# A change to a kernel

A Trainium2 kernel in Tile. Each change is traced through the code before it is run; then its result is given, and at the end why.

## The inputs

From the reference program:

~~~python
D_MODEL = 1024
BATCH = 1
SEQ = 256
DEPTH = 2
GRID_W = 64
CTX_LEN = 256
N_MIXERS = 2
N_LRU_LAYERS = (DEPTH + N_MIXERS - 1) // N_MIXERS
N_ATTN_LAYERS = DEPTH // N_MIXERS
D_RNN = D_MODEL
N_LRU_BLOCKS = 8
LRU_BLOCK = D_RNN // N_LRU_BLOCKS
CONV_W = 4
LRU_C = 8.0
HEAD_DIM = 64
N_HEADS = D_MODEL // HEAD_DIM
N_KV_HEADS = 4
KV_GROUP = N_HEADS // N_KV_HEADS
ROPE_THETA = 10000.0
Q_BLOCK = 128
N_EXPERTS = 16
N_EXPERT_GROUPS = 4
EXPERTS_PER_GROUP = N_EXPERTS // N_EXPERT_GROUPS
TOP_K = 2
EXPERT_FF = 512
N_MOD = 6
EPS = 1e-6
kernel_name = "hybrid_rglru_gqa_grouped_moe_dit"
~~~

The reference program's inputs, by name, type and shape:

~~~text
x: float32 [1, 256, 1024]
c: float32 [1, 1024]
ctx: float32 [1, 256, 1024]
c_ctx: float32 [1024]
ada_w: float32 [2, 1024, 6144]
ada_b: float32 [2, 6144]
norm_mix_w: float32 [2, 1024]
norm_ffn_w: float32 [2, 1024]
lru_in_w: float32 [1, 1024, 2048]
lru_conv_w: float32 [1, 4, 1024]
lru_conv_b: float32 [1, 1024]
lru_gate_a_w: float32 [1, 2, 8, 128, 128]
lru_gate_a_b: float32 [1, 2, 1024]
lru_gate_x_w: float32 [1, 2, 8, 128, 128]
lru_gate_x_b: float32 [1, 2, 1024]
lru_lambda: float32 [1, 2, 1024]
lru_out_w: float32 [1, 1024, 1024]
attn_qkv_w: float32 [1, 1024, 1536]
attn_q_norm_w: float32 [1, 64]
attn_k_norm_w: float32 [1, 64]
attn_o_w: float32 [1, 1024, 1024]
router_w: float32 [1024, 16]
router_b: float32 [16]
moe_w1: float32 [2, 16, 1024, 512]
moe_w3: float32 [2, 16, 1024, 512]
moe_w2: float32 [2, 16, 512, 1024]
~~~

## The kernel

This version passes the check below. Parts that the changes do not touch are left out, as marked.

~~~python
from contextlib import ExitStack
import concourse.bass as bass
import concourse.tile as tile
from concourse import mybir
from concourse._compat import with_exitstack
F32 = mybir.dt.float32
BF16 = mybir.dt.bfloat16
I32 = mybir.dt.int32
AF = mybir.ActivationFunctionType
ALU = mybir.AluOpType
AX = mybir.AxisListType
ET = mybir.EngineType
D = 1024
NK = 8
E = 16
FF = 512
EPS = 1e-6
NW = 7
FAR = 8192
FILL0, FILL1, FILL2 = range(0, 4), range(4, 10), range(10, 12)
C_ID, C_LT, C_IO, C_D2, C_D4 = 0, 128, 256, 512, 640
C_COS, C_SIN = 768, 896
C_LM = 1024
C_P = 1040
C_J = 1041
C_CG = 1044
C_N = 1108
@with_exitstack
def hybrid_kernel(ctx: ExitStack, tc: tile.TileContext, x, c, ctxt, c_ctx, ada_w, ada_b, norm_mix_w, norm_ffn_w,
# ... lines 30 to 33 left out
    PSUM = bass.MemoryType.PSUM
    cp = ctx.enter_context(tc.tile_pool(name="const", bufs=1))
    wp = ctx.enter_context(tc.tile_pool(name="weights", bufs=NW))
    ps = ctx.enter_context(tc.tile_pool(name="psum", bufs=8, space=PSUM))
    dp = ctx.enter_context(tc.tile_pool(name="dram", bufs=1, space=bass.MemoryType.DRAM))
    def bank(name="bank"):
        return ps.tile([128, 512], F32, tag="bank", name=name)
    def show(name, ap):
        if dbg is not None and name in dbg:
            nc.gpsimd.dma_start(dbg[name], ap)
    jobs = []
    live = {}
    state = {"sent": 0}
    counts, wanted = {}, {}
    def kview(w, n0, n1):
        return w[:, n0:n1].rearrange("(k p) f -> p k f", p=128)
    def add_job(key, parts):
        jobs.append((key, parts))
    def send():
# ... lines 53 to 56 left out
        t = wp.tile([128, 4096], F32, tag="w", name="w")
# ... lines 58 to 63 left out
        for lo, hi, src in parts:
# ... lines 65 to 69 left out
        live[key] = t
    def take(key):
        return live[key]
    def done(key):
        live.pop(key)
        send()
    def ada_job(i, n):
        add_job(("ada", i, n), [(0, 4096, kview(ada_w[i], n * 512, n * 512 + 512))])
# ... lines 78 to 92 left out
    def moe_jobs(i):
        for e in range(E):
            add_job(("w1", i, e), [(0, 4096, kview(moe_w1[i][e], 0, FF))])
            add_job(("w3", i, e), [(0, 4096, kview(moe_w3[i][e], 0, FF))])
            add_job(("w2", i, e), [(0, 4096, moe_w2[i][e].rearrange("(k p) f -> p k f", p=128))])
# ... lines 98 to 109 left out
    cst = cp.tile([128, C_N], F32, name="cst")
    nc.scalar.dma_start(cst, cf)
    ident = cst[:, C_ID:C_ID + 128]
    init = ExitStack()
    ip = init.enter_context(tc.tile_pool(name="init", bufs=1))
    crow = ip.tile([16, 128], F32, name="crow")
    nc.scalar.dma_start(crow[0:8, :], c_ctx.rearrange("(k p) -> k p", p=128))
    nc.scalar.dma_start(crow[8:16, :], c[0].rearrange("(k p) -> k p", p=128))
    xr = cp.tile([128, 4, D], F32, name="xr")
# ... lines 119 to 122 left out
    v1 = ip.tile([128, 128], F32, name="v1")
    v2 = ip.tile([128, 128], F32, name="v2")
    nc.gpsimd.memset(v2, 0.0)
    def rows(t, at, src):
        n = src.shape[0]
        nc.scalar.dma_start(t[at:at + n, :], src)
# ... lines 129 to 136 left out
    rw = cp.tile([128, NK, E], F32, name="rw")
    nc.scalar.dma_start(rw, router_w.rearrange("(k p) e -> p k e", p=128))
    rb = cp.tile([128, E], F32, name="rb")
    nc.scalar.dma_start(rb, router_b.unsqueeze(0).to_broadcast([128, E]))
    qkw = cp.tile([128, 2, 64], F32, name="qkw")
    nc.scalar.dma_start(qkw[:, 0, :], attn_q_norm_w.to_broadcast([128, 64]))
    nc.scalar.dma_start(qkw[:, 1, :], attn_k_norm_w.to_broadcast([128, 64]))
    eps = cp.tile([128, 1], F32, name="eps")
# ... lines 145 to 147 left out
    st = cp.tile([128, NK, 32], F32, name="st")
# ... lines 149 to 154 left out
    vt = cp.tile([128, 256], F32, name="vt")
# ... lines 156 to 160 left out
    lt_b = cp.tile([128, 128], BF16, name="lt_b")
    nc.vector.tensor_copy(lt_b, cst[:, C_LT:C_LT + 128])
    io_b = cp.tile([128, 256], BF16, name="io_b")
    nc.vector.tensor_copy(io_b, cst[:, C_IO:C_IO + 256])
    dup_b = cp.tile([128, 256], BF16, name="dup_b")
    nc.vector.tensor_copy(dup_b, cst[:, C_D2:C_D2 + 256])
    ones_b = cp.tile([128, 128], BF16, name="ones_b")
    nc.vector.memset(ones_b, 1.0)
    adT = [cp.tile([128, 48, 2], F32, name=f"adT{i}") for i in range(2)]
    adx = ctx.enter_context(tc.tile_pool(name="adx", bufs=2))
    def ada(i, n):
        w = take(("ada", i, n)).rearrange("p (k f) -> p k f", k=NK)
        pa = bank()
        for r in range(2):
            for g in range(4):
                nc.tensor.matmul(pa[32 * g:32 * g + 32, :], st[:, 4 * r + g, :], w[:, 4 * r + g, :],
                                 start=r == 0, stop=r == 1, skip_group_check=True, tile_position=(0, 32 * g))
        done(("ada", i, n))
        ra = adx.tile([128, 512], F32, tag="ra", name="ra")
        nc.scalar.activation(ra, pa, AF.Copy)
        pb = bank()
        for q in range(4):
            nc.tensor.transpose(pb[:, q * 128:(q + 1) * 128], ra[:, q * 128:(q + 1) * 128], ident)
        rs = adx.tile([128, 4, 2], F32, tag="rs", name="rs")
        nc.vector.tensor_reduce(rs, pb.rearrange("p (q g j) -> p q j g", q=4, g=4)[:, :, 0:2, :], AX.X, ALU.add)
        nc.vector.tensor_add(adT[i][:, 4 * n:4 * n + 4, :], rs,
                             adab[:, i * 48 + 4 * n:i * 48 + 4 * n + 4].unsqueeze(2).to_broadcast([128, 4, 2]))
    SH_M, SC_M, G_M, SH_F, SC_F, G_F = range(6)
    def vec(i, m):
        return adT[i][:, m * 8:m * 8 + 8, :]
    def scale_vec(i, m, gain0, name):
        t = cp.tile([128, NK, 2], F32, name=name)
        g = vt[:, gain0 + i * 8:gain0 + i * 8 + 8].unsqueeze(2).to_broadcast([128, NK, 2])
        nc.vector.scalar_tensor_tensor(t, vec(i, m), 1.0, g, ALU.add, ALU.mult)
        return t
    def spread(dst, v, j):
        for h in range(2):
            pb = bank()
            for k in range(4):
                nc.tensor.matmul(pb[:, k * 128:(k + 1) * 128], v[:, 4 * h + k, j:j + 1].to_broadcast([128, 128]),
                                 ident, start=True, stop=True)
            nc.scalar.activation(dst[:, h * 512:(h + 1) * 512], pb, AF.Copy)
    def rstds(pool, srcs, junk):
        n = len(srcs)
        ss = pool.tile([128, 4], F32, tag="ss", name="ss")
        for a, s in enumerate(srcs):
            nc.scalar.activation(junk, s, AF.Square, accum_out=ss[:, a:a + 1])
        nc.scalar.activation(ss[:, 0:n], ss[:, 0:n], AF.Sqrt, bias=eps, scale=1.0 / D)
        rr = pool.tile([128, 4], F32, tag="rr", name="rr")
        nc.vector.reciprocal(rr[:, 0:n], ss[:, 0:n])
        return rr
    def mixer_in(pool, i, hT):
        junk = pool.tile([128, D], F32, tag="junk", name="junk", bufs=1)
        rr = rstds(pool, [xr[:, a, :] for a in range(4)], junk)
        A = scale_vec(i, SC_M, 96, f"am{i}")
        B = vec(i, SH_M)
        for j in range(2):
            xn = pool.tile([128, 2, D], F32, tag="xn", name="xn")
# ... lines 219 to 229 left out
    class Router:
        def __init__(self, i, chunks, pool):
            self.i, self.chunks, self.pool = i, chunks, pool
            C = len(chunks)
            self.conds = sorted({a // 2 for a in chunks})
            self.hr = dp.tile([128 * C, D], F32, name=f"hr{i}")
            self.yr = dp.tile([256 * C, D], F32, name=f"yr{i}")
            self.lg = cp.tile([128, C, E], F32, name=f"lg{i}")
            self.gm, self.ab, self.bb = {}, {}, {}
            for j in self.conds:
                self.gm[j] = pool.tile([128, D], F32, name=f"gm{j}", bufs=1)
                self.ab[j] = pool.tile([128, D], F32, name=f"ab{j}", bufs=1)
                self.bb[j] = pool.tile([128, D], F32, name=f"bb{j}", bufs=1)
        def spreads(self):
            A = scale_vec(self.i, SC_F, 112, f"af{self.i}")
            for j in self.conds:
                spread(self.gm[j], vec(self.i, G_M), j)
                spread(self.ab[j], A, j)
                spread(self.bb[j], vec(self.i, SH_F), j)
        def residual(self, n, half, pb):
            a = self.chunks[n]
            sl = slice(half * 512, half * 512 + 512)
            t = self.pool.tile([128, 512], F32, tag="rt", name="rt")
            nc.vector.tensor_mul(t, pb, self.gm[a // 2][:, sl])
            nc.vector.tensor_add(xr[:, a, sl], xr[:, a, sl], t)
        def norm(self, n):
            q, a = self.pool, self.chunks[n]
            ss = q.tile([128, 1], F32, tag="ss", name="ss")
            junk = q.tile([128, D], BF16, tag="junk", name="junk", bufs=1)
# ... lines 259 to 261 left out
            h = q.tile([128, D], F32, tag="h", name="h")
# ... lines 263 to 268 left out
        def turn(self, n):
            h = self.h
            self.hT = hT = self.pool.tile([128, D], F32, tag="hT", name="hT", bufs=1)
            for s in range(2):
                pb = bank()
                for k in range(4):
                    kk = 4 * s + k
                    nc.tensor.transpose(pb[:, k * 128:(k + 1) * 128], h[:, kk * 128:(kk + 1) * 128], ident)
                if s == 0:
                    nc.scalar.activation(hT[:, 0:512], pb, AF.Copy)
                else:
                    nc.vector.tensor_copy(hT[:, 512:1024], pb)
        def logits(self, n):
            pl = bank()
            for k in range(NK):
                nc.tensor.matmul(pl[:, 0:E], self.hT[:, k * 128:(k + 1) * 128], rw[:, k, :], start=k == 0, stop=k == NK - 1)
            nc.vector.tensor_add(self.lg[:, n, :], pl[:, 0:E], rb)
    def project_out(R, src, key):
        w = [take((key, s)).rearrange("p (k f) -> p k f", k=4) for s in range(2)]
        C = len(R.chunks)
        for n in range(C + 1):
            for half in range(2):
                if n < C:
                    pb = bank()
                    for k in range(NK):
                        nc.tensor.matmul(pb, src[:, k, n * 128:(n + 1) * 128], w[k // 4][:, k % 4, half * 512:half * 512 + 512],
                                         start=k == 0, stop=k == NK - 1)
                if n > 0:
                    (R.turn, R.logits)[half](n - 1)
                if n < C:
                    R.residual(n, half, pb)
            if n < C:
                R.norm(n)
            if n == C - 1:
                done((key, 0))
                done((key, 1))
    for n in range(4):
        ada(0, n)
    k8 = cp.tile([128, 16], F32, name="k8")
    k8n = cp.tile([128, 16], F32, name="k8n")
    k4 = cp.tile([128, 16], F32, name="k4")
    sw = cp.tile([128, 4, 16], F32, name="sw")
    def lambda_terms():
        nl, w, s, s2 = (sw[:, a, :] for a in range(4))
# ... lines 313 to 330 left out
    with tc.tile_pool(name="big0", bufs=1) as bp:
        hctx = ExitStack()
        hp = hctx.enter_context(tc.tile_pool(name="h0", bufs=1))
        hT = hp.tile([128, NK, 512], F32, name="hT")
        yT = bp.tile([128, NK, 512], F32, name="yT")
        with tc.tile_pool(name="n0", bufs=2) as n0:
            mixer_in(n0, 0, hT)
        show("hT0", hT)
        with tc.tile_pool(name="m0", bufs=1) as mp:
            upad = [mp.tile([128, 2, 260], F32, name=f"upad{a}") for a in range(2)]
            for a in range(2):
                nc.gpsimd.memset(upad[a], 0.0)
            def front(b):
# ... lines 344 to 352 left out
                uc = mp.tile([128, 512], F32, tag="uc", name="uc", bufs=2)
# ... lines 354 to 359 left out
            def gate_mm(b, uc):
                g = take("gates").rearrange("p (m d n e) -> p m d n e", m=2, d=2, n=8)
                r = {}
                for m in range(2):
                    for d in range(2):
                        pg = bank()
                        nc.tensor.matmul(pg, g[:, m, d, b, :], uc, start=True, stop=True)
                        t = mp.tile([128, 512], F32, tag=f"g{m}{d}", name=f"g{m}{d}")
# ... lines 368 to 373 left out
            def back(b, uc, r, pg):
                e = {}
                for d in range(2):
                    col = d * 8 + b
                    e[d] = mp.tile([128, 512], F32, tag=f"e{d}", name=f"e{d}")
                    nc.scalar.activation(e[d], r[0, d], AF.Exp, scale=k8n[:, col:col + 1])
                    nc.scalar.activation(r[0, d], r[0, d], AF.Tanh, scale=k4[:, col:col + 1])
                gl = mp.tile([128, 512], F32, tag="gl", name="gl")
# ... lines 382 to 385 left out
                for d in range(2):
# ... lines 387 to 389 left out
                    h = mp.tile([128, 512], F32, tag=f"h{d}", name=f"h{d}")
# ... lines 391 to 400 left out
            def gelu_mm(b):
                w = take(("ing", b // 4)).rearrange("p (k f) -> p k f", k=NK)
                cs = slice((b % 4) * 128, (b % 4) * 128 + 128)
                pg = bank()
                for k in range(NK):
                    nc.tensor.matmul(pg, w[:, k, cs], hT[:, k, :], start=k == 0, stop=k == NK - 1)
                if b % 4 == 3:
                    done(("ing", b // 4))
                return pg
# ... lines 410 to 422 left out
        with tc.tile_pool(name="o0", bufs=2) as op:
# ... lines 424 to 429 left out
    def moe(R, filler):
        with ExitStack() as ctx2:
            moe_(R, ctx2.enter_context(tc.tile_pool(name=f"route{R.i}", bufs=1)), filler)
    def moe_(R, rp, filler):
        i, chunks, conds, hr, yr, lg = R.i, R.chunks, R.conds, R.hr, R.yr, R.lg
        C = len(chunks)
        T = 128 * C
        gf = {j: rp.tile([128, D], F32, name=f"gf{j}") for j in conds}
        with tc.tile_pool(name=f"r{i}", bufs=1) as q:
            filler()
            for j in conds:
                spread(gf[j], vec(i, G_F), j)
            def small(shape, name, dt=F32):
                return q.tile(shape, dt, name=name, bufs=1)
# ... lines 444 to 490 left out
            cn = rp.tile([128, E], I32, name="cn")
# ... lines 492 to 495 left out
            ps1 = rp.tile([128, C * E], F32, name="ps1")
# ... lines 497 to 502 left out
            V = rp.tile([128, C, E, 6], BF16, name="V")
# ... lines 504 to 512 left out
        ps1v = ps1.rearrange("p (c e) -> p c e", c=C)
        work = ExitStack()
        wk = work.enter_context(tc.tile_pool(name=f"moe{i}", bufs=2))
        def lists(es, b0, nb, pool, tag):
            ne = len(es)
            pr = bank()
            for x, e in enumerate(es):
                ohs = []
                for n in range(C):
                    oh = wk.tile([128, 256], BF16, tag="oh", name="oh", bufs=C + 1)
                    if b0 == 0:
                        nc.vector.tensor_scalar(oh[:, 0:128 * nb], io_b[:, 0:128 * nb], ps1v[:, n, e:e + 1], None, ALU.is_equal)
                    else:
                        nc.vector.tensor_scalar(oh[:, 0:128 * nb], io_b[:, 0:128 * nb], 128.0 * b0, ps1v[:, n, e:e + 1],
                                                ALU.add, ALU.is_equal)
                    ohs.append(oh)
                for b in range(nb):
                    at = (b * ne + x) * 6
                    for n in range(C):
                        nc.tensor.matmul(pr[:, at:at + 6], ohs[n][:, b * 128:(b + 1) * 128], V[:, n, e, :],
                                         start=n == 0, stop=n == C - 1)
            m = nb * ne
            w = m * 6
            r1 = wk.tile([128, w], BF16, tag=f"r1{tag}", name="r1", bufs=1)
            nc.vector.tensor_copy(r1, pr[:, 0:w])
            p2 = bank()
            for v in range(2):
                nc.tensor.matmul(p2[:, v * w:(v + 1) * w], dup_b[:, v * 128:(v + 1) * 128], r1, start=True, stop=True)
            r = wk.tile([128, 3, m, 6], F32, tag=f"r{tag}", name="r", bufs=1)
            nc.vector.tensor_copy(r[:, 0].rearrange("p e c -> p (e c)"), r1)
            gi = pool.tile([128, m], I32, tag=f"gi{tag}", name="gi")
            f = wk.tile([128, 3, m], F32, tag=f"f{tag}", name="f", bufs=1)
            nc.vector.scalar_tensor_tensor(f[:, 0], r[:, 0, :, 1], 128.0, r[:, 0, :, 0], ALU.mult, ALU.add)
            nc.vector.tensor_scalar(gi, f[:, 0], float(FAR), None, ALU.add)
            nc.vector.tensor_copy(r[:, 1:3].rearrange("p v e c -> p (v e c)"), p2[:, 0:2 * w])
            yi = pool.tile([128, 3, m], I32, tag=f"yi{tag}", name="yi")
            nc.vector.scalar_tensor_tensor(f, r[:, :, :, 2], 128.0, r[:, :, :, 0], ALU.mult, ALU.add)
            for v in range(3):
                nc.vector.tensor_scalar(yi[:, v], f[:, v], float(1 << v), cst[:, C_J + v:C_J + v + 1], ALU.mult, ALU.add)
            gt = pool.tile([128, 3, m], F32, tag=f"gt{tag}", name="gt")
            nc.vector.tensor_add(gt, r[:, :, :, 5], r[:, :, :, 4])
            nc.vector.tensor_add(gt, gt, r[:, :, :, 3])
            return {(e, b0 + b): (gi[:, b * ne + x:b * ne + x + 1], yi[:, :, b * ne + x:b * ne + x + 1],
                                  gt[:, :, b * ne + x:b * ne + x + 1]) for x, e in enumerate(es) for b in range(nb)}
        NX = 3
        xg = [wk.tile([128, D], F32, name=f"xg{a}", bufs=1) for a in range(NX)]
        xh = wk.tile([128, D], F32, name="xh", bufs=1)
        for t in xg + [xh]:
            nc.gpsimd.memset(t, 0.0)
        def gather(dst, idx, rows=128):
            nc.gpsimd.indirect_dma_start(out=dst[0:rows, :], out_offset=None, in_=hr[:, :],
                                         in_offset=bass.IndirectOffsetOnAxis(ap=idx[0:rows, :], axis=0),
                                         bounds_check=T - 1, oob_is_err=False)
        def turn(src, tag, bufs=2):
            hT = wk.tile([128, NK, 128], F32, tag=tag, name="hTe", bufs=bufs)
            for s in range(2):
                pb = bank()
                for k in range(4):
                    kk = 4 * s + k
                    nc.tensor.transpose(pb[:, k * 128:(k + 1) * 128], src[:, kk * 128:(kk + 1) * 128], ident)
                dst = hT[:, 4 * s:4 * s + 4, :].rearrange("p k t -> p (k t)")
                if s == 0:
                    nc.vector.tensor_copy(dst, pb)
                else:
                    nc.scalar.activation(dst, pb, AF.Copy)
            return hT
        def up(v, hT, W1, W3, s):
            G = 1 << v
            Tn = 128 // G
            fg = FF // G
            p1, p3 = bank(), bank()
            for pw, W in ((p1, W1), (p3, W3)):
                for k in range(NK):
                    for g in range(G):
                        nc.tensor.matmul(pw[g * Tn:(g + 1) * Tn, 0:fg], hT[:, k, 0:Tn], W[:, k, g * fg:(g + 1) * fg],
                                         start=k == 0, stop=k == NK - 1, skip_group_check=True)
            nc.scalar.activation(s[:, 0:fg], p1[:, 0:fg], AF.Silu)
            nc.vector.tensor_mul(s[:, 0:fg], s[:, 0:fg], p3[:, 0:fg])
        def down(v, s, W2, gt, yi):
            G = 1 << v
            Tn = 128 // G
            fg = FF // G
            nq = 4 // G
            pa = bank()
            aT = wk.tile([128, 512], F32, tag="aT", name="aT")
            for q in range(nq):
                nc.tensor.transpose(pa[:, q * 128:(q + 1) * 128], s[:, q * 128:(q + 1) * 128], ident)
            if nq > 1:
                hf = fg // 2
                nc.vector.tensor_copy(aT[:, 0:hf], pa[:, 0:hf])
                nc.scalar.activation(aT[:, hf:fg], pa[:, hf:fg], AF.Copy)
            else:
                nc.vector.tensor_copy(aT[:, 0:fg], pa[:, 0:fg])
            y = wk.tile([128, D], F32, tag="y", name="y")
            dg = D // G
            order = sorted(range(4), key=lambda f: (f % nq, f))
            for h in range(2 if G == 1 else 1):
                py = bank()
                wd = min(dg, 512)
                for z, f in enumerate(order):
                    g, q = divmod(f, nq)
                    for j in range(G):
                        nc.tensor.matmul(py[j * Tn:(j + 1) * Tn, 0:wd], aT[:, q * 128 + g * Tn:q * 128 + (g + 1) * Tn],
                                         W2[:, f, j * dg + h * 512:j * dg + h * 512 + wd],
                                         start=z == 0, stop=z == 3, skip_group_check=True)
                nc.scalar.activation(y[:, h * 512:h * 512 + wd], py[:, 0:wd], AF.Copy, scale=gt[:, v, :])
            nc.gpsimd.indirect_dma_start(out=yr[:, :].rearrange("r (g f) -> (r g) f", g=G),
                                         out_offset=bass.IndirectOffsetOnAxis(ap=yi[:, v, :], axis=0),
                                         in_=y[:, 0:dg], in_offset=None, bounds_check=2 * T * G - 1, oob_is_err=False)
        def pick(n, base, fn, vs=(0, 1, 2)):
            if len(vs) == 1:
                fn(vs[0])
                return
            with tc.If(n > base + (64 >> vs[0])) as cmp:
                fn(vs[0])
            with cmp.Else():
                pick(n, base, fn, vs[1:])
        main = [ET.PE, ET.Activation, ET.DVE, ET.Pool]
        info, nreg, npool = {}, {}, {}
        def fetch(e):
            npool[e] = nc.values_load(cn[0:1, e:e + 1], engines=[ET.Pool], min_val=0, max_val=T)
            with tc.If(npool[e] > 0):
                pick(npool[e], 0, lambda v: gather(xg[e % NX], info[e, 0][0], 128 >> v))
        def fetch_next(e):
            with tc.If(npool[e] > 128):
                gather(xh, info[e, 1][0])
        groups = {0: [0, 1], 2: [2, 3, 4, 5], 6: [6, 7, 8, 9, 10], 11: [11, 12, 13, 14, 15]}
        info.update(lists(groups[0], 0, 2, rp, "g0"))
        fetch(0)
        fetch(1)
        fetch_next(0)
        hTs = {0: turn(xg[0], "hTe")}
        for e in range(E):
            if e + 2 < E:
                if e + 2 in groups:
                    info.update(lists(groups[e + 2], 0, 2, rp, f"g{e + 2}"))
                fetch(e + 2)
            W1, W3, W2 = [take((w, i, e)).rearrange("p (k f) -> p k f", k=n) for w, n in (("w1", 8), ("w3", 8), ("w2", 4))]
            n = nc.values_load(cn[0:1, e:e + 1], engines=main, min_val=0, max_val=T)
            hT = hTs.pop(e)
            s = wk.tile([128, FF], F32, tag="s", name="s")
            s1 = wk.tile([128, FF], F32, tag="s1", name="s1", bufs=1)
            def rest(b):
                with tc.If(n > 128 * b):
                    one = lists([e], b, 1, wk, "x")[e, b]
                    gather(xh, one[0])
                    hT2 = turn(xh, "hTx", 1)
                    s2 = wk.tile([128, FF], F32, tag="s2", name="s2", bufs=1)
                    up(0, hT2, W1, W3, s2)
                    down(0, s2, W2, one[2], one[1])
                    if b + 1 < C:
                        rest(b + 1)
            with tc.If(n > 0):
                pick(n, 0, lambda v: up(v, hT, W1, W3, s))
                with tc.If(n > 128):
                    hT1 = turn(xh, "hTx", 1)
                    pick(n, 128, lambda v: up(v, hT1, W1, W3, s1))
                    if C > 2:
                        rest(2)
            if e + 1 < E:
                fetch_next(e + 1)
            done(("w1", i, e))
            done(("w3", i, e))
            if e + 1 < E:
                hTs[e + 1] = turn(xg[(e + 1) % NX], "hTe")
            with tc.If(n > 0):
                pick(n, 0, lambda v: down(v, s, W2, info[e, 0][2], info[e, 0][1]))
                with tc.If(n > 128):
                    pick(n, 128, lambda v: down(v, s1, W2, info[e, 1][2], info[e, 1][1]))
            if e + 1 < E:
                done(("w2", i, e))
        work.close()
        with tc.tile_pool(name=f"fin{i}", bufs=2) as q:
            for n, a in enumerate(chunks):
                yy = q.tile([128, 2, D], F32, tag="yy", name="yy")
# ... lines 688 to 699 left out
    with ExitStack() as hctx:
        hp = hctx.enter_context(tc.tile_pool(name="h1", bufs=1))
        hT = hp.tile([128, NK, 512], F32, name="hT1")
        bctx = ExitStack()
        bp = bctx.enter_context(tc.tile_pool(name="big1", bufs=1))
        kT = bp.tile([128, 4, 512], F32, name="kT")
        vv = bp.tile([128, 4, 256], F32, name="vv")
        qT = bp.tile([128, 8, 256], F32, name="qT")
        with tc.tile_pool(name="n1", bufs=2) as n1:
            mixer_in(n1, 1, hT)
        with ExitStack() as actx:
            ap = actx.enter_context(tc.tile_pool(name="a1", bufs=2))
            rope = ap.tile([128, 2, 2, 2, 64], F32, name="rope", bufs=1)
# ... lines 713 to 721 left out
            def project(key, chunk_list):
                w = take(key).rearrange("p (k f) -> p k f", k=NK)
                res = []
                for a in chunk_list:
                    pb = bank()
                    for k in range(NK):
                        nc.tensor.matmul(pb, hT[:, k, a * 128:(a + 1) * 128], w[:, k, :], start=k == 0, stop=k == NK - 1)
                    res.append(pb)
                done(key)
                return res
            def head_rstd(pbs, nh):
                n = len(pbs)
                ss = ap.tile([128, n, nh], F32, tag=f"hs{nh}", name="hss", bufs=1)
                for a, pb in enumerate(pbs):
                    sq = ap.tile([128, 512], F32, tag="sq", name="sq")
                    nc.scalar.activation(sq[:, 0:nh * 64], pb[:, 0:nh * 64], AF.Square)
                    nc.vector.tensor_reduce(ss[:, a, :], sq[:, 0:nh * 64].rearrange("p (h f) -> p h f", f=64), AX.X, ALU.add)
                nc.scalar.activation(ss, ss, AF.Sqrt, bias=eps, scale=1.0 / 64)
                nc.vector.reciprocal(ss, ss)
                return ss
            def rotate(dst, qn, m, n, nh):
                co = rope[:, m, n, 0, :].unsqueeze(1).to_broadcast([128, nh, 64])
                nc.vector.tensor_mul(dst, qn, co)
                dv = qn.rearrange("p h (a t f) -> p h a t f", a=2, t=2)
                sv = rope[:, m, n, 1, :].rearrange("p (a t f) -> p a t f", a=2, t=2)
                tmp = ap.tile([128, 512], F32, tag="rtmp", name="rtmp")
                tv = tmp[:, 0:nh * 64].rearrange("p (h a t f) -> p h a t f", a=2, t=2, f=16)
                for t in range(2):
                    for a2 in range(2):
                        nc.vector.tensor_mul(tv[:, :, a2, t, :], dv[:, :, a2, 1 - t, :],
                                             sv[:, a2, t, :].unsqueeze(1).to_broadcast([128, nh, 16]))
                nc.vector.tensor_add(dst, dst, tmp[:, 0:nh * 64].rearrange("p (h f) -> p h f", f=64))
            def keys(kvs):
                rs = head_rstd(kvs, 4)
                for a in range(4):
                    nc.scalar.activation(vv[:, a, :], kvs[a][:, 256:512], AF.Copy)
                    kn = ap.tile([128, 4, 64], F32, tag="kn", name="kn")
                    nc.vector.tensor_mul(kn, kvs[a][:, 0:256].rearrange("p (h f) -> p h f", f=64),
                                         rs[:, a, :].unsqueeze(2).to_broadcast([128, 4, 64]))
                    kd = ap.tile([128, 4, 2, 64], F32, tag="kd", name="kd")
# ... lines 762 to 770 left out
            def queries(half, qs):
                rs = head_rstd(qs, 8)
                for n in range(2):
                    qn = ap.tile([128, 8, 64], F32, tag="qn", name="qn")
                    nc.vector.tensor_mul(qn, qs[n].rearrange("p (h f) -> p h f", f=64),
                                         rs[:, n, :].unsqueeze(2).to_broadcast([128, 8, 64]))
                    qq = ap.tile([128, 8, 64], F32, tag="qq", name="qq")
# ... lines 778 to 792 left out
        with tc.tile_pool(name="a2", bufs=2) as ap:
            oT = hT[:, :, 0:256]
            pT, pes = {}, {}
            def score(pr, u, n):
# ... lines 797 to 800 left out
                mx = ap.tile([128, 2], F32, tag="mx", name="mx", bufs=4)
                nc.vector.tensor_reduce(mx[:, 0:1], sb, AX.X, ALU.max)
                nc.vector.tensor_scalar(mx[:, 0:1], mx[:, 0:1], -0.125, None, ALU.mult)
                pe = ap.tile([128, 512], F32, tag="pe", name="pe", bufs=4)
# ... lines 805 to 808 left out
            def flip(pr, u, n):
                if n == 0:
                    pT[pr, u] = ap.tile([128, 4, 256], F32, tag=f"pT{u}", name="pT")
                pe = pes.pop((pr, u, n))
                tb = bank()
                for s in range(4):
                    nc.tensor.transpose(tb[:, s * 128:(s + 1) * 128], pe[:, s * 128:(s + 1) * 128], ident)
                dst = pT[pr, u][:, :, n * 128:(n + 1) * 128]
                if n == 0:
                    nc.vector.tensor_copy(dst, tb.rearrange("p (s t) -> p s t", s=4))
                else:
                    nc.scalar.activation(dst, tb.rearrange("p (s t) -> p s t", s=4), AF.Copy)
            def weigh(pr):
                kv = pr // 2
                ob = bank()
                for s in range(4):
                    for u in range(2):
                        nc.tensor.matmul(ob[64 * u:64 * u + 64, 0:256], vv[:, s, kv * 64:kv * 64 + 64], pT[pr, u][:, s, :],
                                         start=s == 0, stop=s == 3, skip_group_check=True)
                nc.scalar.activation(oT[:, pr, :], ob[:, 0:256], AF.Copy)
# ... lines 829 to 838 left out
        with tc.tile_pool(name="o1", bufs=2) as op:
# ... lines 840 to 842 left out
    show("xr2", xr)
    moe(R1, lambda: [ada(1, n) for n in FILL2])
def _constants():
    import numpy as np
    a = np.zeros((128, C_N), np.float32)
    i = np.arange(128)
    a[:, C_ID:C_ID + 128] = np.eye(128)
    a[:, C_LT:C_LT + 128] = i[:, None] < i[None, :]
    a[:, C_IO:C_IO + 256] = np.arange(256) + 1
    a[:, C_D2:C_D2 + 128] = i[:, None] == i[None, :] % 64
    a[:, C_D4:C_D4 + 128] = i[:, None] == i[None, :] % 32
    half = np.float32(16)
    inv = np.float32(10000.0) ** (-np.arange(16, dtype=np.float32) / half)
    t = np.arange(256)
    for ax, pos in enumerate((t // 64, t % 64)):
        ang = pos.astype(np.float32)[:, None] * inv
        for n in range(2):
            co, si = np.cos(ang[n * 128:n * 128 + 128]), np.sin(ang[n * 128:n * 128 + 128])
            at = C_COS + n * 64 + ax * 32
            a[:, at:at + 16] = co
            a[:, at + 16:at + 32] = co
            at = C_SIN + n * 64 + ax * 32
            a[:, at:at + 16] = -si
            a[:, at + 16:at + 32] = si
    e = np.arange(4)
    a[:, C_LM:C_LM + 16] = (e[None, :] < e[:, None]).reshape(-1)
    a[:, C_P] = i
    for v in range(3):
        a[:, C_J + v] = FAR * (1 << v) + i // (128 >> v)
    a[:, C_CG:C_CG + 64] = np.repeat(np.arange(4) - FAR // 128, 16)
    return a
_INS = ['x', 'c', 'ctx', 'c_ctx', 'ada_w', 'ada_b', 'norm_mix_w', 'norm_ffn_w', 'lru_in_w', 'lru_conv_w', 'lru_conv_b',
        'lru_gate_a_w', 'lru_gate_a_b', 'lru_gate_x_w', 'lru_gate_x_b', 'lru_lambda', 'lru_out_w', 'attn_qkv_w',
        'attn_q_norm_w', 'attn_k_norm_w', 'attn_o_w', 'router_w', 'router_b', 'moe_w1', 'moe_w3', 'moe_w2']
_OUTS = [((1, 256, 1024), 'float32')]
def kernel(**inputs):
# ... lines 879 to 885 left out
    for name in _INS + ['consts']:
        a = _constants() if name == 'consts' else _np.ascontiguousarray(inputs[name])
        arrays[f"in_{name}_dram"] = a
        args.append(nc.dram_tensor(f"in_{name}_dram", a.shape, _mybir.dt.from_np(a.dtype), kind="ExternalInput").ap())
    for i, (shape, dtype) in enumerate(_OUTS):
        dt = _mybir.dt.from_np(_np.dtype(dtype))
        args.append(nc.dram_tensor(f"out_{i}_dram", shape, dt, kind="ExternalOutput").ap())
# ... lines 893 to 898 left out
~~~

## The check

Each version is built for the chip and then run in the instruction-level simulator with its race detector on. The run must end, and the outputs must be finite and agree with the reference within bounds. A version can fail by a data race, a semaphore race, a deadlock, NaN or inf, wrong values, a read of memory that it has not written, or a refusal by the build. The simulator fills memory that was never written with NaN and refuses most reads of bytes that still belong to an earlier tile. Tile gives a tile its slot at its first write; tiles of one tag take their slots in the order in which the code first writes them, while other ready work may be reordered; a deadlock over slots is found when the kernel is built.

## Change 1, to the kernel above

~~~diff
--- before.py
+++ after.py
@@ -34,10 +34,14 @@
     PSUM = bass.MemoryType.PSUM
     cp = ctx.enter_context(tc.tile_pool(name="const", bufs=1))
     wp = ctx.enter_context(tc.tile_pool(name="weights", bufs=NW))
-    ps = ctx.enter_context(tc.tile_pool(name="psum", bufs=8, space=PSUM))
+    banks = {}
+    def open_banks(name):
+        banks["ctx"] = ExitStack()
+        banks["pool"] = banks["ctx"].enter_context(tc.tile_pool(name=name, bufs=8, space=PSUM))
+    open_banks("psum0")
     dp = ctx.enter_context(tc.tile_pool(name="dram", bufs=1, space=bass.MemoryType.DRAM))
     def bank(name="bank"):
-        return ps.tile([128, 512], F32, tag="bank", name=name)
+        return banks["pool"].tile([128, 512], F32, tag="bank", name=name)
     def show(name, ap):
         if dbg is not None and name in dbg:
             nc.gpsimd.dma_start(dbg[name], ap)
@@ -434,11 +438,8 @@
         i, chunks, conds, hr, yr, lg = R.i, R.chunks, R.conds, R.hr, R.yr, R.lg
         C = len(chunks)
         T = 128 * C
-        gf = {j: rp.tile([128, D], F32, name=f"gf{j}") for j in conds}
         with tc.tile_pool(name=f"r{i}", bufs=1) as q:
             filler()
-            for j in conds:
-                spread(gf[j], vec(i, G_F), j)
             def small(shape, name, dt=F32):
                 return q.tile(shape, dt, name=name, bufs=1)
             G4 = C * 4
@@ -513,48 +514,55 @@
         ps1v = ps1.rearrange("p (c e) -> p c e", c=C)
         work = ExitStack()
         wk = work.enter_context(tc.tile_pool(name=f"moe{i}", bufs=2))
-        def lists(es, b0, nb, pool, tag):
-            ne = len(es)
-            pr = bank()
-            for x, e in enumerate(es):
-                ohs = []
+        banks["ctx"].close()
+        mp = work.enter_context(tc.tile_pool(name=f"psm{i}", bufs=2, space=PSUM))
+        def mbank(tag, bufs):
+            return mp.tile([128, 512], F32, tag=tag, name=tag, bufs=bufs)
+        class Lists:
+            def __init__(self, e, b0, nb, pool, tag):
+                self.e, self.b0, self.nb, self.pool, self.tag = e, b0, nb, pool, tag
+            def match(self):
+                self.ohs = []
+                w = 128 * self.nb
                 for n in range(C):
-                    oh = wk.tile([128, 256], BF16, tag="oh", name="oh", bufs=C + 1)
-                    if b0 == 0:
-                        nc.vector.tensor_scalar(oh[:, 0:128 * nb], io_b[:, 0:128 * nb], ps1v[:, n, e:e + 1], None, ALU.is_equal)
+                    oh = wk.tile([128, w], BF16, tag=f"oh{self.tag}", name="oh", bufs=C)
+                    at = ps1v[:, n, self.e:self.e + 1]
+                    if self.b0 == 0:
+                        nc.vector.tensor_scalar(oh[:, 0:w], io_b[:, 0:w], at, None, ALU.is_equal)
                     else:
-                        nc.vector.tensor_scalar(oh[:, 0:128 * nb], io_b[:, 0:128 * nb], 128.0 * b0, ps1v[:, n, e:e + 1],
-                                                ALU.add, ALU.is_equal)
-                    ohs.append(oh)
-                for b in range(nb):
-                    at = (b * ne + x) * 6
+                        nc.vector.tensor_scalar(oh[:, 0:w], io_b[:, 0:w], 128.0 * self.b0, at, ALU.add, ALU.is_equal)
+                    self.ohs.append(oh)
+            def collect(self):
+                self.pr = mbank("ls", 1)
+                w = self.nb * 6
+                for b in range(self.nb):
                     for n in range(C):
-                        nc.tensor.matmul(pr[:, at:at + 6], ohs[n][:, b * 128:(b + 1) * 128], V[:, n, e, :],
-                                         start=n == 0, stop=n == C - 1)
-            m = nb * ne
-            w = m * 6
-            r1 = wk.tile([128, w], BF16, tag=f"r1{tag}", name="r1", bufs=1)
-            nc.vector.tensor_copy(r1, pr[:, 0:w])
-            p2 = bank()
-            for v in range(2):
-                nc.tensor.matmul(p2[:, v * w:(v + 1) * w], dup_b[:, v * 128:(v + 1) * 128], r1, start=True, stop=True)
-            r = wk.tile([128, 3, m, 6], F32, tag=f"r{tag}", name="r", bufs=1)
-            nc.vector.tensor_copy(r[:, 0].rearrange("p e c -> p (e c)"), r1)
-            gi = pool.tile([128, m], I32, tag=f"gi{tag}", name="gi")
-            f = wk.tile([128, 3, m], F32, tag=f"f{tag}", name="f", bufs=1)
-            nc.vector.scalar_tensor_tensor(f[:, 0], r[:, 0, :, 1], 128.0, r[:, 0, :, 0], ALU.mult, ALU.add)
-            nc.vector.tensor_scalar(gi, f[:, 0], float(FAR), None, ALU.add)
-            nc.vector.tensor_copy(r[:, 1:3].rearrange("p v e c -> p (v e c)"), p2[:, 0:2 * w])
-            yi = pool.tile([128, 3, m], I32, tag=f"yi{tag}", name="yi")
-            nc.vector.scalar_tensor_tensor(f, r[:, :, :, 2], 128.0, r[:, :, :, 0], ALU.mult, ALU.add)
-            for v in range(3):
-                nc.vector.tensor_scalar(yi[:, v], f[:, v], float(1 << v), cst[:, C_J + v:C_J + v + 1], ALU.mult, ALU.add)
-            gt = pool.tile([128, 3, m], F32, tag=f"gt{tag}", name="gt")
-            nc.vector.tensor_add(gt, r[:, :, :, 5], r[:, :, :, 4])
-            nc.vector.tensor_add(gt, gt, r[:, :, :, 3])
-            return {(e, b0 + b): (gi[:, b * ne + x:b * ne + x + 1], yi[:, :, b * ne + x:b * ne + x + 1],
-                                  gt[:, :, b * ne + x:b * ne + x + 1]) for x, e in enumerate(es) for b in range(nb)}
-        NX = 3
+                        nc.tensor.matmul(self.pr[:, b * 6:b * 6 + 6], self.ohs[n][:, b * 128:(b + 1) * 128],
+                                         V[:, n, self.e, :], start=n == 0, stop=n == C - 1)
+                self.r1 = wk.tile([128, w], BF16, tag=f"r1{self.tag}", name="r1", bufs=1)
+                nc.vector.tensor_copy(self.r1, self.pr[:, 0:w])
+            def index(self):
+                m, w, tag = self.nb, self.nb * 6, self.tag
+                for v in range(2):
+                    nc.tensor.matmul(self.pr[:, 64 + v * w:64 + (v + 1) * w], dup_b[:, v * 128:(v + 1) * 128], self.r1,
+                                     start=True, stop=True)
+                r = wk.tile([128, 3, m, 6], F32, tag=f"r{tag}", name="r", bufs=1)
+                nc.vector.tensor_copy(r[:, 0].rearrange("p e c -> p (e c)"), self.r1)
+                bufs = 1 if tag == "x" else 4
+                gi = self.pool.tile([128, m], I32, tag=f"gi{tag}", name="gi", bufs=bufs)
+                f = wk.tile([128, 3, m], F32, tag=f"f{tag}", name="f", bufs=1)
+                nc.vector.scalar_tensor_tensor(f[:, 0], r[:, 0, :, 1], 128.0, r[:, 0, :, 0], ALU.mult, ALU.add)
+                nc.vector.tensor_scalar(gi, f[:, 0], float(FAR), None, ALU.add)
+                nc.vector.tensor_copy(r[:, 1:3].rearrange("p v e c -> p (v e c)"), self.pr[:, 64:64 + 2 * w])
+                yi = self.pool.tile([128, 3, m], I32, tag=f"yi{tag}", name="yi", bufs=bufs)
+                nc.vector.scalar_tensor_tensor(f, r[:, :, :, 2], 128.0, r[:, :, :, 0], ALU.mult, ALU.add)
+                for v in range(3):
+                    nc.vector.tensor_scalar(yi[:, v], f[:, v], float(1 << v), cst[:, C_J + v:C_J + v + 1], ALU.mult, ALU.add)
+                gt = self.pool.tile([128, 3, m], F32, tag=f"gt{tag}", name="gt", bufs=bufs)
+                nc.vector.tensor_add(gt, r[:, :, :, 5], r[:, :, :, 4])
+                nc.vector.tensor_add(gt, gt, r[:, :, :, 3])
+                self.gi, self.yi, self.gt = gi, yi, gt
+        NX = 2
         xg = [wk.tile([128, D], F32, name=f"xg{a}", bufs=1) for a in range(NX)]
         xh = wk.tile([128, D], F32, name="xh", bufs=1)
         for t in xg + [xh]:
@@ -563,24 +571,18 @@
             nc.gpsimd.indirect_dma_start(out=dst[0:rows, :], out_offset=None, in_=hr[:, :],
                                          in_offset=bass.IndirectOffsetOnAxis(ap=idx[0:rows, :], axis=0),
                                          bounds_check=T - 1, oob_is_err=False)
-        def turn(src, tag, bufs=2):
-            hT = wk.tile([128, NK, 128], F32, tag=tag, name="hTe", bufs=bufs)
+        def turn(src, hT):
             for s in range(2):
-                pb = bank()
+                pb = mbank("tp", 2)
                 for k in range(4):
                     kk = 4 * s + k
                     nc.tensor.transpose(pb[:, k * 128:(k + 1) * 128], src[:, kk * 128:(kk + 1) * 128], ident)
-                dst = hT[:, 4 * s:4 * s + 4, :].rearrange("p k t -> p (k t)")
-                if s == 0:
-                    nc.vector.tensor_copy(dst, pb)
-                else:
-                    nc.scalar.activation(dst, pb, AF.Copy)
-            return hT
+                nc.vector.tensor_copy(hT[:, 4 * s:4 * s + 4, :].rearrange("p k t -> p (k t)"), pb)
         def up(v, hT, W1, W3, s):
             G = 1 << v
             Tn = 128 // G
             fg = FF // G
-            p1, p3 = bank(), bank()
+            p1, p3 = mbank("up", 2), mbank("up", 2)
             for pw, W in ((p1, W1), (p3, W3)):
                 for k in range(NK):
                     for g in range(G):
@@ -588,26 +590,21 @@
                                          start=k == 0, stop=k == NK - 1, skip_group_check=True)
             nc.scalar.activation(s[:, 0:fg], p1[:, 0:fg], AF.Silu)
             nc.vector.tensor_mul(s[:, 0:fg], s[:, 0:fg], p3[:, 0:fg])
-        def down(v, s, W2, gt, yi):
+        def flip(v, s, aT):
+            fg = FF >> v
+            pa = mbank("pa", 1)
+            for q in range(fg // 128):
+                nc.tensor.transpose(pa[:, q * 128:(q + 1) * 128], s[:, q * 128:(q + 1) * 128], ident)
+            nc.vector.tensor_copy(aT[:, 0:fg], pa[:, 0:fg])
+        def down(v, aT, W2, ls, b):
             G = 1 << v
             Tn = 128 // G
-            fg = FF // G
             nq = 4 // G
-            pa = bank()
-            aT = wk.tile([128, 512], F32, tag="aT", name="aT")
-            for q in range(nq):
-                nc.tensor.transpose(pa[:, q * 128:(q + 1) * 128], s[:, q * 128:(q + 1) * 128], ident)
-            if nq > 1:
-                hf = fg // 2
-                nc.vector.tensor_copy(aT[:, 0:hf], pa[:, 0:hf])
-                nc.scalar.activation(aT[:, hf:fg], pa[:, hf:fg], AF.Copy)
-            else:
-                nc.vector.tensor_copy(aT[:, 0:fg], pa[:, 0:fg])
             y = wk.tile([128, D], F32, tag="y", name="y")
             dg = D // G
             order = sorted(range(4), key=lambda f: (f % nq, f))
             for h in range(2 if G == 1 else 1):
-                py = bank()
+                py = mbank("py", 2)
                 wd = min(dg, 512)
                 for z, f in enumerate(order):
                     g, q = divmod(f, nq)
@@ -615,74 +612,111 @@
                         nc.tensor.matmul(py[j * Tn:(j + 1) * Tn, 0:wd], aT[:, q * 128 + g * Tn:q * 128 + (g + 1) * Tn],
                                          W2[:, f, j * dg + h * 512:j * dg + h * 512 + wd],
                                          start=z == 0, stop=z == 3, skip_group_check=True)
-                nc.scalar.activation(y[:, h * 512:h * 512 + wd], py[:, 0:wd], AF.Copy, scale=gt[:, v, :])
+                nc.vector.tensor_scalar(y[:, h * 512:h * 512 + wd], py[:, 0:wd], ls.gt[:, v, b:b + 1], None, ALU.mult)
             nc.gpsimd.indirect_dma_start(out=yr[:, :].rearrange("r (g f) -> (r g) f", g=G),
-                                         out_offset=bass.IndirectOffsetOnAxis(ap=yi[:, v, :], axis=0),
+                                         out_offset=bass.IndirectOffsetOnAxis(ap=ls.yi[:, v, b:b + 1], axis=0),
                                          in_=y[:, 0:dg], in_offset=None, bounds_check=2 * T * G - 1, oob_is_err=False)
-        def pick(n, base, fn, vs=(0, 1, 2)):
-            if len(vs) == 1:
-                fn(vs[0])
-                return
-            with tc.If(n > base + (64 >> vs[0])) as cmp:
-                fn(vs[0])
-            with cmp.Else():
-                pick(n, base, fn, vs[1:])
+        def pick(n, base, fn, none=None):
+            with tc.If(n > base + 64) as c0:
+                fn(0)
+            with c0.Else():
+                with tc.If(n > base + 32) as c1:
+                    fn(1)
+                with c1.Else():
+                    with tc.If(n > base) as c2:
+                        fn(2)
+                    if none is not None:
+                        with c2.Else():
+                            none()
         main = [ET.PE, ET.Activation, ET.DVE, ET.Pool]
-        info, nreg, npool = {}, {}, {}
+        info, npool = {}, {}
         def fetch(e):
             npool[e] = nc.values_load(cn[0:1, e:e + 1], engines=[ET.Pool], min_val=0, max_val=T)
-            with tc.If(npool[e] > 0):
-                pick(npool[e], 0, lambda v: gather(xg[e % NX], info[e, 0][0], 128 >> v))
+            pick(npool[e], 0, lambda v: gather(xg[e % NX], info[e].gi[:, 0:1], 128 >> v))
         def fetch_next(e):
             with tc.If(npool[e] > 128):
-                gather(xh, info[e, 1][0])
-        groups = {0: [0, 1], 2: [2, 3, 4, 5], 6: [6, 7, 8, 9, 10], 11: [11, 12, 13, 14, 15]}
-        info.update(lists(groups[0], 0, 2, rp, "g0"))
-        fetch(0)
-        fetch(1)
+                gather(xh, info[e].gi[:, 1:2])
+        def new_hT():
+            return wk.tile([128, NK, 128], F32, tag="hTe", name="hTe")
+        for e in range(3):
+            info[e] = Lists(e, 0, 2, rp, "m")
+            info[e].match()
+            info[e].collect()
+            info[e].index()
+            if e < 2:
+                fetch(e)
         fetch_next(0)
-        hTs = {0: turn(xg[0], "hTe")}
+        hT = new_hT()
+        turn(xg[0], hT)
+        fetch(2)
         for e in range(E):
-            if e + 2 < E:
-                if e + 2 in groups:
-                    info.update(lists(groups[e + 2], 0, 2, rp, f"g{e + 2}"))
-                fetch(e + 2)
             W1, W3, W2 = [take((w, i, e)).rearrange("p (k f) -> p k f", k=n) for w, n in (("w1", 8), ("w3", 8), ("w2", 4))]
             n = nc.values_load(cn[0:1, e:e + 1], engines=main, min_val=0, max_val=T)
-            hT = hTs.pop(e)
-            s = wk.tile([128, FF], F32, tag="s", name="s")
-            s1 = wk.tile([128, FF], F32, tag="s1", name="s1", bufs=1)
+            nxt = new_hT() if e + 1 < E else None
+            aT = wk.tile([128, 512], F32, tag="aT", name="aT", bufs=1)
+            aT1 = wk.tile([128, 512], F32, tag="aT1", name="aT1", bufs=1)
+            if e + 3 < E:
+                info[e + 3] = Lists(e + 3, 0, 2, rp, "m")
+                info[e + 3].match()
             def rest(b):
                 with tc.If(n > 128 * b):
-                    one = lists([e], b, 1, wk, "x")[e, b]
-                    gather(xh, one[0])
-                    hT2 = turn(xh, "hTx", 1)
-                    s2 = wk.tile([128, FF], F32, tag="s2", name="s2", bufs=1)
+                    one = Lists(e, b, 1, wk, "x")
+                    one.match()
+                    one.collect()
+                    one.index()
+                    gather(xh, one.gi)
+                    hT2 = wk.tile([128, NK, 128], F32, tag="hTx", name="hTx", bufs=1)
+                    turn(xh, hT2)
+                    s2 = wk.tile([128, FF], F32, tag="s", name="s2")
                     up(0, hT2, W1, W3, s2)
-                    down(0, s2, W2, one[2], one[1])
+                    aT2 = wk.tile([128, FF], F32, tag="aT2", name="aT2", bufs=1)
+                    flip(0, s2, aT2)
+                    down(0, aT2, W2, one, 0)
                     if b + 1 < C:
                         rest(b + 1)
-            with tc.If(n > 0):
-                pick(n, 0, lambda v: up(v, hT, W1, W3, s))
-                with tc.If(n > 128):
-                    hT1 = turn(xh, "hTx", 1)
-                    pick(n, 128, lambda v: up(v, hT1, W1, W3, s1))
-                    if C > 2:
-                        rest(2)
+            def ahead():
+                if e + 1 < E:
+                    turn(xg[(e + 1) % NX], nxt)
+            def first(v):
+                s = wk.tile([128, FF], F32, tag="s", name="s")
+                up(v, hT, W1, W3, s)
+                ahead()
+                flip(v, s, aT)
+                if v == 0:
+                    with tc.If(n > 128):
+                        hT1 = wk.tile([128, NK, 128], F32, tag="hTx", name="hTx", bufs=1)
+                        turn(xh, hT1)
+                        def again(v1):
+                            s1 = wk.tile([128, FF], F32, tag="s", name="s1")
+                            up(v1, hT1, W1, W3, s1)
+                            flip(v1, s1, aT1)
+                        pick(n, 128, again)
+                        if C > 2:
+                            rest(2)
+            def second(v):
+                down(v, aT, W2, info[e], 0)
+                if v == 0:
+                    with tc.If(n > 128):
+                        pick(n, 128, lambda v1: down(v1, aT1, W2, info[e], 1))
+            pick(n, 0, first, ahead)
+            if e + 3 < E:
+                info[e + 3].collect()
+            done(("w1", i, e))
+            done(("w3", i, e))
+            pick(n, 0, second)
+            if e + 3 < E:
+                info[e + 3].index()
+                fetch(e + 3)
             if e + 1 < E:
                 fetch_next(e + 1)
-            done(("w1", i, e))
-            done(("w3", i, e))
-            if e + 1 < E:
-                hTs[e + 1] = turn(xg[(e + 1) % NX], "hTe")
-            with tc.If(n > 0):
-                pick(n, 0, lambda v: down(v, s, W2, info[e, 0][2], info[e, 0][1]))
-                with tc.If(n > 128):
-                    pick(n, 128, lambda v: down(v, s1, W2, info[e, 1][2], info[e, 1][1]))
-            if e + 1 < E:
                 done(("w2", i, e))
+            hT = nxt
         work.close()
+        open_banks(f"psum{i + 1}")
         with tc.tile_pool(name=f"fin{i}", bufs=2) as q:
+            gf = {j: q.tile([128, D], F32, name=f"gf{j}", bufs=1) for j in conds}
+            for j in conds:
+                spread(gf[j], vec(i, G_F), j)
             for n, a in enumerate(chunks):
                 yy = q.tile([128, 2, D], F32, tag="yy", name="yy")
                 for s in range(2):
@@ -842,6 +876,7 @@
             project_out(R1, oT, "o")
     show("xr2", xr)
     moe(R1, lambda: [ada(1, n) for n in FILL2])
+    banks["ctx"].close()
 def _constants():
     import numpy as np
     a = np.zeros((128, C_N), np.float32)
~~~

### Trace

1. The diff, in order.
- PSUM pool `ps` becomes `banks["pool"]`, opened by `open_banks`, which can be closed and reopened; `bank()` follows it.
- `gf` and its `spread` calls leave `rp` and the `r{i}` block.
- `moe_` closes the 8-bank pool and opens `psm{i}` with tags `ls` 1, `tp` 2, `up` 2, `pa` 1, `py` 2.
- `lists` becomes class `Lists` (match, collect, index), one expert at a time; `gi`/`yi`/`gt` get 4 slots.
- `NX` goes from 3 to 2; `turn` fills a given tile; `down` splits into `flip` and `down`; copies move to VectorE; `pick` gains a `none` branch.
- The expert loop is reordered; `turn` of the next expert moves inside the branches.
- After `work.close()` a new 8-bank pool opens and `gf` is built in `fin{i}`. A final close is added.

2. PSUM space. 1+2+2+1+2 = 8 banks, each tile 512 fp32 = 2 KiB, so `psm{i}` fits exactly when no other PSUM pool is open. `banks["ctx"].close()` stands before it; `work.close()` closes it before `open_banks(f"psum{i + 1}")`. Sequence: psum0, psm0, psum1, psm1, psum2, final close. Within PSUM every close precedes the next open. Does any printed `bank()` call fall while only `psm` is open? `filler()` runs before the close, `spread` for `gf` after the reopening; the loop uses `mbank` only. The close happens with SBUF pools opened later still open, so it is nested only per memory space; the printed code shows no rule against it, and this remains some uncertainty.

3. `gf` inputs. `vec(i, G_F)` reads `adT[i]`, columns 40 to 47, in `cp`, written by `ada` for n = 10 and 11. For layer 1 `FILL2` supplies them in `filler()`, before the loop. `adT` outlives the loop, so the late `spread` finds them. Its readers are in left-out lines of `fin`, under the same name `gf`, and now follow the definition.

4. `Lists` layout. With one expert, w = 12 and m = 2. `collect` writes columns 0:6 and 6:12; `index` writes 64:76 and 76:88. Do the later `start=True` matmuls harm the first results? The Trainium skill says the first matmul's flag clears bits over the bank and quadrants, not data, and groups 0 and 1 are finished before the next opens. `r1` was copied beforehand in code order. The copy `self.pr[:, 64:64 + 2 * w]` covers 24 columns, matching `r[:, 1:3]` of 2·2·6. Block b is column b in `gi`, `yi`, `gt`, as `fetch`, `fetch_next` and `down` index it. That layout agrees.

5. The single `ls` bank. Trip e = 0: `match(3)`, then `pick(n, 0, first, ahead)`, inside which `rest(2)` may collect and index its own `ls` tile, then `collect(3)`, then `index(3)`. Could `rest` want the bank while expert 3 holds it? Expert 3's first write to `pr` comes after `rest`, and its last read comes before trip 1. The order closes this. The `ohm` tag holds C tiles from match to collect; `rest` uses `ohx`, a different tag, so no cycle there. `r1m` has one slot, freed by `index` before the next `collect`.

6. Four-slot indices. Before the loop experts 0, 1, 2 take three slots, and `index(3)` the fourth, after `second` of expert 0. On trip 1, `index(4)` needs expert 0's slot: its readers were the gathers and `down(…, info[0], …)`, all of trip 0 or earlier. Middle trip e = 7: expert 10 takes expert 6's slot. Last: e = 12 indexes 15; trips 13 to 15 index nothing. No tile is read after its slot's next writer.

7. Two gather buffers. `fetch(0)` fills `xg[0]`, `fetch(1)` `xg[1]`; `turn(xg[0], hT)` precedes `fetch(2)` into `xg[0]`. Trip 0: `ahead` turns `xg[1]`, then `fetch(3)` writes `xg[1]`. Trip 7: `ahead` turns `xg[0]` (expert 8), then `fetch(10)` writes `xg[0]`. Trip 14 turns `xg[1]` for 15. Always a read, then the overwrite, tracked by Tile. Rows not gathered hold zeros from `memset` or old finite rows, and `up` takes only `0:Tn`.

8. `xh`. `fetch_next(0)` fills it; `first(0)` turns it into `hT1`; `rest` may overwrite it; `fetch_next(e + 1)` follows both. `npool[e + 1]` was loaded by an earlier `fetch`. Three Pool counts are alive at that point; no printed register limit is exceeded by anything that can be counted.

9. Is `nxt` written on every path? `first` calls `ahead()` for v = 0, 1, 2, and `none` covers n = 0. The four branches exclude one another and exhaust n ≥ 0. `c2.Else()` directly follows its If. So each next `hT` is filled exactly once; `hTe` has two slots, for e and e + 1.

10. `aT` and `aT1`. `flip` writes `aT[:, 0:fg]` under the same n test by which `second` reads it. Does `down` stay inside? v = 2: fg = 128, nq = 1, q = 0, g up to 3, columns 0:128. v = 1: nq = 2, columns 0:256. `aT1` is written under n > 128 and read under n > 128, both within v = 0, which n > 128 implies. At n = 200, `again` and `down` both choose v = 0 by n > 192. One slot each suffices: the next `flip` follows the last `down`.

11. Other one-slot tags. `hTx`: `hT1` is last read by `again`, then `rest` writes its own. Tag `s` has two slots; each tile ends at its `flip`. `aT2` ends at `down` before `rest(b + 1)`. `pa` ends at the VectorE copy, before the next flip. `up` takes two slots for `p1` and `p3`, `p1` released after the Silu activation and `p3` after the multiply. No circular wait appears.

12. Operand legality. `tensor_scalar(y, py, ls.gt[:, v, b:b + 1], None, ALU.mult)` has one PSUM tensor input and a [128, 1] fp32 pointer scalar in SBUF, legal on VectorE per the Trainium skill. `flip` and `turn` read fp32 PSUM into SBUF. GpSimd touches only SBUF and DRAM. `y[:, 0:dg]` is wholly written for G = 1, 2, 4 before the scatter.

13. Weights. `done` still goes w1, w3, w2 per expert, with w2 skipped last; `rest` reads all three before the first `done`. SBUF shrinks: one `xg` (4 KiB), `gf` out of `rp`, two fewer `s` tiles, against `aT2` and `ohx`.

14. Weighing. No fault was found. The riskiest new access is `fetch(e + 3)` into `xg[(e + 1) % 2]`, closed by `ahead` running on every path earlier in the same trip. Residual doubt lies in closing the PSUM pool midway and in left-out lines. The forecast is a pass.

Verdict before the run: it passes the check (chance of passing: 80 in 100).

### Result

The version passed the check.

## Why change 1 passed

A near version deadlocked:

~~~text
DeadlockException: Deadlock detected!
Tile oh_1948 (needed by I-1750, BassTileConditionalBlock from kernel.py::620) is waiting for a slot of tag 'oh' (without tag= or offset=, a tile's tag is its name) of pool 'moe0' (bufs=4); all of that tag's slots are held by oh_1742, oh_1744, oh_1746, oh_1748.
Tile w_2295 (needed by I-2296, InstDMACopy from kernel.py::73) is waiting for a slot of tag 'w' (without tag= or offset=, a tile's tag is its name) of pool 'weights' (bufs=7); all of that tag's slots are held by w_1113, w_1334, w_1336, w_1378, w_1399, w_1420, w_1441.
If the tiles on a line above must be live at the same time, raise bufs= for their tag or give some of them another tag.
[cut]
~~~

From that version to this one:

~~~diff
--- before.py
+++ after.py
@@ -526,5 +526,5 @@
                 w = 128 * self.nb
                 for n in range(C):
-                    oh = wk.tile([128, 256], BF16, tag="oh", name="oh", bufs=C)
+                    oh = wk.tile([128, w], BF16, tag=f"oh{self.tag}", name="oh", bufs=C)
                     at = ps1v[:, n, self.e:self.e + 1]
                     if self.b0 == 0:
~~~

The easiest place to break is the hold of match tiles across the conditional block. In each trip with `e + 3 < E`, `info[e + 3].match()` writes C tiles before `pick(n, 0, first, ahead)`. Their readers, the matmuls in `info[e + 3].collect()`, come after that block. Inside the block `rest(b)` calls `one.match()`, which needs C more tiles. The line `tag=f"oh{self.tag}"` puts the first set in `ohm` and the second in `ohx`, each with `bufs=C`, so neither waits on the other.

The near version gave both sets the tag `oh` with `bufs=C`, here 4. Its message says that `oh_1948`, needed by a `BassTileConditionalBlock`, waits while `oh_1742`, `oh_1744`, `oh_1746` and `oh_1748` hold all four. Those four are likely the look-ahead set: they are released only by `collect()` after the block, and the block cannot start while they hold all of the tag's slots. The `weights` line is likely a consequence, since the matmuls that read the held weights are inside the block or after it.

The rule comes from the message and the code: a conditional block is scheduled as one unit, so slots it needs must not be held by tiles whose last reader can run only after it. In the kernel before the change, `lists` wrote and read its `oh` tiles within one call, with no block between.

On a chip. No chip run of this version is shown, and a pass in the simulator leaves that open.

The trace in hindsight. The forecast was right. Step 5 decided it: it named the hold from match to collect and closed it with "`ohx`, a different tag", which is exactly the line the near version lacks. The numbers recount: 8 PSUM banks, 24 copied columns, expert 10 taking expert 6's slot, two fewer `s` slots. The pass settles, for the build and the simulator, the doubts about closing the PSUM pool midway and about the live Pool counts. Step 3 rested partly on the left-out readers of `gf` in the `fin` block.

To carry over. When a helper is split so that its tiles are written before a conditional block and read after it, check that no code inside the block takes tiles of the same tag unless the slots cover both sets.
